# A change to a kernel

A Trainium2 kernel in raw Bass. Each change is traced through the code before it is run; then its result is given, and at the end why.

## The inputs

From the reference program:

~~~python
D_MODEL = 1024
BATCH = 1
SEQ = 2048
DEPTH = 1
CHUNK = 64
CONV_WIDTH = 3
D_CONV = D_MODEL
HEAD_DIM = 64
N_HEADS = D_MODEL // HEAD_DIM
D_RWKV = N_HEADS * HEAD_DIM
DECAY_RANK = 64
AAA_RANK = 64
VMIX_RANK = 32
GATE_RANK = 128
N_EXPERTS = 32
N_GROUPS = 8
EXPERTS_PER_GROUP = N_EXPERTS // N_GROUPS
TOP_K = 2
D_EXPERT = 512
M_BLK = 128
NORM_EPS = 1e-6
LN_X_EPS = 64e-5
N_PLAIN = 3 * D_CONV + 2 * D_MODEL
N_SHIFT = 3 * D_RWKV + DECAY_RANK + AAA_RANK + GATE_RANK
N_IN = N_PLAIN + N_SHIFT
kernel_name = 'hybrid_conv_rwkv7_grouped_moe_trunk'
_drawn_inputs = setup_inputs
def setup_inputs(seed: int = 0) -> dict:
    key = jax.random.key(seed)
    ks = jax.random.split(key, 32)
    f32 = jnp.float32
    nrm = lambda k, shape, scale: jax.random.normal(k, shape, f32) * scale
    inv = lambda n: float(n) ** -0.5
    return {
        'x': nrm(ks[0], (BATCH, SEQ, D_MODEL), 1.0),
        'c': nrm(ks[1], (BATCH, D_MODEL), 1.0),
        'w_ada': nrm(ks[2], (DEPTH, D_MODEL, 6 * D_MODEL), 0.5 * inv(D_MODEL)),
        'b_ada': nrm(ks[3], (DEPTH, 6 * D_MODEL), 0.01),
        'norm1_gain': 1.0 + nrm(ks[4], (DEPTH, D_MODEL), 0.05),
        'norm2_gain': 1.0 + nrm(ks[5], (DEPTH, D_MODEL), 0.05),
        'w_in': nrm(ks[6], (DEPTH, D_MODEL, N_IN), inv(D_MODEL)),
        'token_mu': jax.random.uniform(ks[7], (DEPTH, N_SHIFT), f32),
        'conv_w': nrm(ks[8], (DEPTH, CONV_WIDTH, D_CONV), inv(CONV_WIDTH)),
        'w0': jnp.linspace(-6.0, -1.0, D_RWKV, dtype=f32)[None, :] + nrm(ks[9], (DEPTH, D_RWKV), 0.1),
        'decay_up': nrm(ks[10], (DEPTH, DECAY_RANK, D_RWKV), 0.1 * inv(DECAY_RANK)),
        'a0': nrm(ks[11], (DEPTH, D_RWKV), 0.1),
        'aaa_up': nrm(ks[12], (DEPTH, AAA_RANK, D_RWKV), 0.5 * inv(AAA_RANK)),
        'gate_up': nrm(ks[13], (DEPTH, GATE_RANK, D_RWKV), inv(GATE_RANK)),
        'k_k': 0.85 + nrm(ks[14], (DEPTH, D_RWKV), 0.05),
        'k_a': 1.0 + nrm(ks[15], (DEPTH, D_RWKV), 0.05),
        'r_k': nrm(ks[16], (DEPTH, N_HEADS, HEAD_DIM), 0.1),
        'ln_x_w': 1.0 + nrm(ks[17], (DEPTH, D_RWKV), 0.05),
        'ln_x_b': nrm(ks[18], (DEPTH, D_RWKV), 0.01),
        'vmix_down': nrm(ks[19], (DEPTH - 1, D_MODEL, VMIX_RANK), inv(D_MODEL)),
        'vmix_up': nrm(ks[20], (DEPTH - 1, VMIX_RANK, D_RWKV), inv(VMIX_RANK)),
        'v0': nrm(ks[21], (DEPTH - 1, D_RWKV), 0.1),
        'w_out': nrm(ks[22], (DEPTH, D_MODEL, D_MODEL), inv(D_MODEL)),
        'w_router': nrm(ks[23], (D_MODEL, N_EXPERTS), inv(D_MODEL)),
        'router_bias': nrm(ks[24], (N_EXPERTS,), 0.01),
        'w_expert_in': nrm(ks[25], (DEPTH, N_EXPERTS, D_MODEL, 2 * D_EXPERT), inv(D_MODEL)),
        'w_expert_out': nrm(ks[26], (DEPTH, N_EXPERTS, D_EXPERT, D_MODEL), inv(D_EXPERT)),
        'final_gain': 1.0 + nrm(ks[27], (D_MODEL,), 0.05),
    }
def setup_inputs(seed=0):
    import zlib
    import numpy as np
    out = dict(_drawn_inputs(seed))
    spreads = {}
    factors = {'decay_up': 8.0,
     'a0': 4.535,
     'k_k': 4.097,
     'k_a': 3.375,
     'ln_x_w': 3.959,
     'ln_x_b': 34.188}
    for name, (base, spread) in spreads.items():
        noise = np.random.default_rng([zlib.crc32(name.encode()), seed]).standard_normal(out[name].shape)
        drawn = base * np.exp(spread * noise) if base else spread * noise
        out[name] = __import__('jax').numpy.asarray(drawn.astype(out[name].dtype))
    for name, factor in factors.items():
        out[name] = (out[name] * factor).astype(out[name].dtype)
    return out
~~~

## The kernel

This version passes the check below. Parts that the changes do not touch are left out, as marked.

~~~python
import math
from contextlib import ExitStack
import concourse.bass as bass
from concourse import mybir
F32 = mybir.dt.float32
I32 = mybir.dt.int32
U32 = mybir.dt.uint32
ALU = mybir.AluOpType
ACT = mybir.ActivationFunctionType
AX = mybir.AxisListType
ds = bass.ds
P = 128
D = 1024
KT = D // P
T = 2048
G = 512
NG = T // G
C = 64
NC = G // C
STEPS = KT * NG
NTILE = T // P
# ... lines 22 to 28 left out
NBLK = (T * 2 + NE * (P - 1)) // P
EPS = 1e-6
LNX_EPS = 64e-5
DECAY_SCALE = -math.exp(-0.5)
TINY_SHIFT = 2.0 ** 30
N_PLAIN = 5 * D
RANK_COL = N_PLAIN + 3 * D
COLS = [("k", N_PLAIN + D), ("r", N_PLAIN), ("v", N_PLAIN + 2 * D), ("ch", 2 * D), ("cc", D), ("cb", 0),
        ("ga", 3 * D), ("gb", 4 * D)]
(Q_MUR, Q_MUK, Q_MUV, Q_KK, Q_KA, Q_A0, Q_W0, Q_RK, Q_LNW, Q_LNB, Q_CW0, Q_CW1, Q_CW2, Q_N1, Q_OMR, Q_OMK,
# ... lines 39 to 61 stand in the diff
ON_DVE = [u for u in PLAN if u[0] != "TR"]
def build(nc, io, out):
    ctx = ExitStack()
    with ctx:
        names = """consts_ready c_sig cond_ready par_rows par_T par_ready ada_done ada_row ada_T ada_col
        mod_ready xn_ready rw_in parq_step rank_done rank_carry rank_scaled rank_mixed rank_out rank_saved
        cleared ups_in gate_in wa_in gd_in par_step zdec_done zaaa_done cum_done norm_done center_done
        var_done gup_done bonus_done proj_done sg_ready a_ready carry_saved ksq_ready norm_max rk_ready
        rkbd_ready kk_ready b_ready ch_copied u_carry u_made cb_gated x_done u_done s_done y_done x_copied
        x_begun x_ahead yT_summed Q_near u_copied S_updated S_init yT_copied merged_ready merged_out gram_done
        gram_evac T_seeded Q_half Q_seeded tok_copied wo_in bcast_rows mix_done mixed x1_ready xn2_ready
        logit_done logit_copied aff_ready rank_mm hot_ready idx_mm idx_ready dest_ready blk_ready gu_done
        sig_ready silu_ready act_ready actT_done actT_ready y2_done y_dve y12 x2_ready o_ready shift_scaled
        shifted operands gates branch km_step rn_step P_step hats rs_step yc_step post_step conv_step sumsq
        ln_done rstd tr_done T_act T_dve index_col chain patterns ada_trip pair_go""".split()
        S = {n: ctx.enter_context(nc.semaphore(n)) for n in names}
# ... lines 78 to 86 left out
        def dram(name, shape, dt=F32):
            return nc.dram_tensor(name, shape, dt, kind="Internal").ap()
        rank_s = dram("rank_s", [2, P, T])
        merged_s = dram("merged_s", [D, T])
        x1_s = dram("x1_s", [T, D])
        xn2_s = dram("xn2_s", [T, D])
# ... lines 93 to 96 left out
        PJ = banks[0:2]
        M0, M1 = banks[2], banks[3]
        SA, SB, SC, SD = DUO[0][:, 1, :], DUO[1][:, 0, :], DUO[1][:, 1, :], DUO[0][:, 0, :]
# ... lines 100 to 120 left out
        hT = sb(main, "hT", [P, KT, T])
# ... lines 122 to 160 left out
        AR = [sb(p4, f"AR{x}", [P, NC, 2 * HD]) for x in range(2)]
        LTb = [sb(p4, f"LTb{x}", [P, NC, 2 * HD]) for x in range(2)]
        GKb = [sb(p4, f"GKb{x}", [P, NC, 2 * HD]) for x in range(2)]
        Tm = sb(p4, "Tm", [P, NC, HD])
        Qm = [sb(p4, f"Qm{x}", [P, NC, HD]) for x in range(2)]
        Zm = sb(p4, "Zm", [P, NC, HD])
        Bb = sb(p4, "Bb", [P, NC, HD])
        Kb = sb(p4, "Kb", [P, NC, HD])
        tok = [sb(p4, f"tok{x}", [P, 3, NC, HD]) for x in range(2)]
# ... lines 170 to 173 left out
        Pb = sb(p4, "Pb", [P, NC, C + 1])
# ... lines 175 to 193 left out
        pcs = [sb(p4, f"pcs{x}", [P, NC]) for x in range(2)]
# ... lines 195 to 275 left out
        def last(i):
            return isinstance(i, int)
# ... lines 278 to 294 left out
        def new8(n):
            return isinstance(n, int) and n < NF
# ... lines 297 to 299 left out
        NDV, NTK = len(ON_DVE), len(ON_ACT)
        def wait_gram(eng, i, u):
            eng.wait_ge(S["gram_done"], i * NUSE + use_at[u] + 1)
        def wait_evac(eng, i, u):
            if u in evac_at:
                eng.wait_ge(S["gram_evac"], i * NDV + evac_at[u] + 1)
            else:
                eng.wait_ge(S["tok_copied"], i * NTK + tok_at[u] + 1)
        def bank(u):
            return PAIRS[pair_of(u)][u[2]]
        def first(i):
            return isinstance(i, int) and i == 0
# ... lines 312 to 316 left out
        XB, YB = PJ, (M0, M1)
        X_LAST, Y_LAST = (SD, SA), (SB, SC)
        def prior(i):
            return None if isinstance(i, int) and i == 0 else i - 1
        def prior2(i):
            return None if isinstance(i, int) and i < 2 else i - 2
# ... lines 323 to 325 left out
        def _(sp):
# ... lines 327 to 387 left out
            def load_step(ct, g, final=False):
# ... lines 389 to 396 left out
                if turn:
                    for j in range(6):
                        sp.wait_ge(S["proj_done"], i * 8 + j + 1)
                        load_col(j, ct + 1)
                if prior2(i) is not None:
# ... lines 402 to 409 left out
                if turn:
                    for j in (6, 7):
                        sp.wait_ge(S["proj_done"], i * 8 + j + 1)
# ... lines 413 to 420 left out
            sp.wait_ge(S["proj_done"], 8 * STEPS)
# ... lines 422 to 427 left out
            def load5(n, s):
                if not (isinstance(n, int) and n < 2):
# ... lines 430 to 476 left out
            def load_expert(n, s, stored=None):
# ... lines 478 to 481 left out
                if stored is not None:
# ... lines 483 to 522 left out
        def _(pool):
# ... lines 524 to 535 left out
            def over8(m):
                return m.unsqueeze(1).to_broadcast([P, NC, HD])
            def hat(i, p, M, n):
                pool.wait_ge(S["operands"], i * 5 + 2)
                pool.wait_ge(S["operands"], i * 5 + n)
                nc.gpsimd.tensor_tensor(M[:, :, :], M[:, :, :],
                                        pcs[p][:, :].unsqueeze(2).to_broadcast([P, NC, HD]), ALU.mult)\
                    .then_inc(S["hats"], 1)
            def seeds(i, p):
                wait_evac(pool, i, ("L", 0, 1, 0))
                nc.gpsimd.tensor_tensor(Tm[:, :, :], Tm[:, :, :], over8(idents[:, :]), ALU.add).then_inc(S["T_seeded"], 1)
                wait_evac(pool, i, ("LT", 0, 0, 0))
# ... lines 548 to 557 left out
                wait_gram(pool, i, ("GK", 0, 1, 0))
# ... lines 559 to 586 left out
            def gather(n, s):
                if not (isinstance(n, int) and n < 2):
# ... lines 589 to 620 left out
        def _(pe):
# ... lines 622 to 689 left out
            def zdec(i):
                pe.wait_ge(S["wa_in"], i * 16 + 16)
                pe.wait_ge(S["ups_in"], tile_no(i) * 32 + 32)
                if not first(i):
                    pe.wait_ge(S["tok_copied"], i * NTK)
# ... lines 695 to 698 left out
            def norm(i):
                pe.wait_ge(S["ksq_ready"], i + 1)
                pe.wait_ge(S["a_ready"], i + 1)
                if prior2(i) is not None:
                    pe.wait_ge(S["yT_summed"], i - 1)
# ... lines 704 to 706 left out
            def gup(i):
                pe.wait_ge(S["gd_in"], i * 16 + 16)
                pe.wait_ge(S["gate_in"], tile_no(i) * 16 + 16)
                if prior2(i) is None:
# ... lines 711 to 714 left out
            def bonus(i):
                pe.wait_ge(S["rk_ready"], i + 1)
                pe.wait_ge(S["rkbd_ready"], i + 1)
                if prior2(i) is None:
                    pe.wait_ge(S["norm_max"], i + 1)
                else:
                    pe.wait_ge(S["rs_step"], i * 2 - 3)
                mm(M0[:, :], rkbd[:, :], rk[:, :], start=True, stop=True).then_inc(S["bonus_done"], 1)
            def centred(q, bk=M1):
                pe.wait_ge(S["yT_summed"], q + 1)
                mm(bk[:, :], center[:, :], yT[:, :], start=True, stop=True).then_inc(S["center_done"], 1)
            def variance(q, bk=M0):
                pe.wait_ge(S["yc_step"], q * 2 + 2)
                mm(bk[:, :], ones_bd[:, :], sq[:, :], start=True, stop=True).then_inc(S["var_done"], 1)
            released = [(S["shifted"], 3, 1), (S["shifted"], 3, 2), (S["shifted"], 3, 3), (S["ch_copied"], 1, 1), (S["u_made"], 1, 1),
                        (S["cb_gated"], 1, 1), (S["gates"], 2, 1), (S["gates"], 2, 2)]
# ... lines 731 to 757 stand in the diff
                mm(xb[a][HALF[h], 2 * HD:3 * HD], GKb[p][HALF[a], 4 * h + k, HD:2 * HD], tok[p][HALF[a], 0, 2 * k + h, :],
                   start=True, stop=True).then_inc(S["x_begun"], 1)
            def seq_x(q, c, p, xb=XB):
                if c == 0:
                    pe.wait_ge(S["S_init"], q + 1)
                else:
                    pe.wait_ge(S["S_updated"], q * NC + c)
                    pe.wait_ge(S["u_copied"], q * NC + c)
                pe.sem_inc(S["pair_go"])
                k, a = divmod(c, 2)
                mm(xb[a][HALF[a], 0:HD], GKb[p][HALF[a], 4 * a + k, HD:2 * HD], tok[p][HALF[a], 0, 2 * k + a, :],
                   start=True, stop=False)
                for h in (1 - a, a):
                    ins = mm(xb[h][HALF[h], 0:HD], AR[p][HALF[h], c, HD:2 * HD], St[HALF[h], c % 2, :],
                             start=h != a, stop=True)
                ins.then_inc(S["x_done"], 1)
            def seq_u(q, c, p, xb=XB):
                pe.wait_ge(S["x_copied"], q * NC + c + 1)
                pe.wait_ge(S["x_ahead"], q * NC + c + 1)
                pe.sem_inc(S["pair_go"])
                ha, h = HALF[c % 2], 1 - c % 2
                mm(xb[h][ha, 0:HD], Qm[p][HALF[h], slot_of(c), :], xsb[HALF[h], :], start=True, stop=False)
                for h in range(2):
                    ins = mm(xb[h][ha, 0:HD], Qm[p][HALF[h], slot_of(c), :], xs[HALF[h], :], start=h == c % 2, stop=True)
                ins.then_inc(S["u_done"], 1)
            def seq_sy(q, c, p, xb=XB, yb=YB):
                pe.wait_ge(S["u_copied"], q * NC + c + 1)
                if c:
                    pe.wait_ge(S["S_updated"], q * NC + c)
                elif not (isinstance(q, int) and q == STEPS - 1):
                    pe.wait_ge(S["branch"], q * 3 + 6)
                pe.sem_inc(S["pair_go"])
                k, a = divmod(c, 2)
                ha, cs = HALF[a], slice(c * C, c * C + C)
                for h in range(2):
                    mm(xb[a][HALF[h], HD:2 * HD], tok[p][ha, 2, 2 * k + h, :], tok[p][ha, 0, 2 * k + h, :],
                       start=True, stop=False)
                for h in range(2):
                    ins = mm(xb[a][HALF[h], HD:2 * HD], tok[p][ha, 1, 2 * k + h, :], ut[ha, h, :],
                             start=False, stop=True)
                ins.then_inc(S["s_done"], 1)
                for h in range(2):
                    mm(yb[a][HALF[h], cs], tok[p][ha, 0, 2 * k + h, :], GKb[p][ha, 4 * h + k, 0:HD],
                       start=True, stop=False)
                for h in range(2):
                    mm(yb[a][HALF[h], cs], ut[ha, h, :], LTb[p][ha, 4 * h + k, 0:HD], start=False, stop=h != a)
                for h in range(2):
# ... lines 805 to 811 stand in the diff
                    return [("LT", 0, b, 0)] if lv == 1 else [("T", lv - 1, b, 0)]
                if kind == "T":
                    return [("Z", lv, b, 0)] + ([("Q", lv - 1, b, 0)] if lv > 1 else [])
                if kind == "Q":
                    return [("Z", lv, b, 0)] + ([("Q", lv - 1, b, 0)] if lv > 1 else [])
                return []
            TILES = ((0, 0), (1, 1), (0, 1), (1, 0))
            def turned(kind, lv, p):
                k = lv % 2 * 2
                for b in range(2):
                    cs = slice(2 * (k + b), 2 * (k + b) + 2)
                    rows = (vt[:, P * (k + b):P * (k + b) + P], Bb[:, cs, :].rearrange("p c t -> p (c t)"),
                            Kb[:, cs, :].rearrange("p c t -> p (c t)"))[lv // 2]
                    tr(bank((kind, lv, b, 0))[:, 0:P], rows, ident[:, :]).then_inc(S["gram_done"], 1)
            def four_tiles(kind, lv, turns, p):
                bks = [bank((kind, lv, b, 0)) for b in range(2)]
                for k in range(2 * turns[0], 2 * turns[-1] + 2):
                    for n, (r, o) in enumerate(TILES):
                        rows, half = HALF[r], HALF[o]
                        a, h = (r, o) if kind == "Z" else (o, r)
                        c, e = 2 * k + a, 4 * h + k
                        one, two = bks[r][half, k * HD:k * HD + HD], bks[r][half, k * P:k * P + P]
                        if kind == "L":
                            ins = mm(one, AR[p][rows, c, HD:2 * HD], Bb[rows, c, :], start=True, stop=True)
                        elif kind == "LT":
                            ins = mm(two, Bb[rows, c, :], AR[p][rows, c, :], start=True, stop=True)
                        elif kind == "GK":
                            ins = mm(two, Kb[rows, c, :], AR[p][rows, c, :], start=True, stop=True)
                        elif kind == "Z":
# ... lines 841 to 845 left out
            def two_tiles(lv, p):
                bks = [bank(("Q", lv, b, 0)) for b in range(2)]
# ... lines 848 to 855 left out
            def product(i, p, kind, lv, turns):
                if 0 in turns:
                    reads = [r for b in range(2) for r in operands_of(kind, lv, b)]
                    held = [u for u in PLAN[:use_at[kind, lv, 0, 0]] if pair_of(u) == pair_of((kind, lv))]
                    reads += held[-2:]
                    if kind == "L" and not first(i):
                        pe.wait_ge(S["gram_evac"], i * NDV)
# ... lines 863 to 866 left out
                    if (kind, lv) == ("Z", 1):
                        pe.wait_ge(S["T_seeded"], i + 1)
                    if (kind, lv) == ("T", 1):
                        pe.wait_ge(S["Q_seeded"], i + 1)
                    if kind == "GK":
                        pe.wait_ge(S["operands"], i * 5 + 5)
                    if kind == "TR":
                        pe.wait_ge((S["shifted"], S["hats"], S["hats"])[lv // 2],
                                   (i * 3 + 3, i * 2 + 1, i * 2 + 2)[lv // 2])
                    pe.sem_inc(S["pair_go"])
                if kind == "TR":
                    turned(kind, lv, p)
                elif kind == "Q":
                    two_tiles(lv, p)
                else:
                    four_tiles(kind, lv, turns, p)
            def inverse_and_recurrence(i, p):
                q = prior(i)
                if q is not None:
                    seq_ahead(q, 0, 1 - p)
                pe.wait_ge(S["operands"], i * 5 + 4)
                for what, name, *more in SCHED:
                    if what == "use":
# ... lines 890 to 900 stand in the diff
                proj(i, 4)
            def tail(i, p):
                q = prior2(i)
                if q is not None:
                    pe.wait_ge(S["P_step"], i * 2 + 2)
                    centred(q)
                proj(i, 5)
                if q is not None:
                    variance(q)
                proj(i, 6)
                gup(i)
                proj(i, 7)
# ... lines 913 to 930 stand in the diff
                    pe.wait_ge(SL["mT_in"][s], uses(n) * 16)
                    if not (isinstance(n, int) and n < 2):
                        pe.wait_ge(S["mixed"], n - 1)
                ins = mm(banks[2 * s + j][:, :], mT[:, s, k, :], wo[:, k, j * 512:j * 512 + 512],
# ... lines 935 to 965 stand in the diff
                    out_mm(n, s, j, k)
            def xn_T(n, s):
                pe.wait_ge(S["xn2_ready"], n + 1)
                for half in range(2):
                    if not first(n):
                        pe.wait_ge((S["T_act"], S["T_dve"])[half], NTILE + n)
                    for k in range(4):
                        kk_ = 4 * half + k
                        ins = tr((SA, SB)[half][:, k * P:k * P + P], xn2[:, s, kk_ * P:kk_ * P + P], ident[:, :])
# ... lines 975 to 985 left out
            pe.wait_ge(S["rs_step"], STEPS * 2 - 1)
# ... lines 987 to 1071 left out
        def _(act):
# ... lines 1073 to 1123 left out
            def copy_begun(q, c, xb=XB):
                act.wait_ge(S["x_begun"], q * NC + c + 1)
                hp = HALF[1 - c % 2]
                fn(xsb[hp, :], xb[c % 2][hp, 2 * HD:3 * HD], ACT.Copy, scale=-1.0).then_inc(S["x_ahead"], 1)
            def copy_x(q, c, xb=XB):
                act.wait_ge(S["x_done"], q * NC + c + 1)
                for hp, bk in zip(HALF, xb):
                    ins = fn(xs[hp, :], bk[hp, 0:HD], ACT.Copy, scale=-1.0)
                ins.then_inc(S["x_copied"], 1)
            def copy_u(q, c, xb=XB):
                act.wait_ge(S["u_done"], q * NC + c + 1)
                ha = HALF[c % 2]
                for h in range(2):
                    ins = fn(ut[ha, h, :], xb[h][ha, 0:HD], ACT.Copy)
                ins.then_inc(S["u_copied"], 1)
            def copy_y(q, yb=YB):
                act.wait_ge(S["y_done"], q * NC + NC)
                if not first(q):
                    act.wait_ge(S["merged_ready"], q)
                for hp, bk in zip(HALF, yb):
                    ins = fn(yT[hp, :], bk[hp, :], ACT.Copy)
                ins.then_inc(S["yT_copied"], 1)
# ... lines 1146 to 1149 left out
            def rstd(q, bk=M0):
                act.wait_ge(S["var_done"], q + 1)
                fn(rs[:, :], bk[:, :], ACT.Ln, scale=1.0 / HD, bias=epsc[:, 1:2]).then_inc(S["rs_step"], 1)
                act.wait_ge(S["rs_step"], q * 2 + 1)
                fn(rs[:, :], rs[:, :], ACT.Exp, scale=-0.5).then_inc(S["rs_step"], 1)
            def step(i, p):
                q, q2 = prior(i), prior2(i)
                act.wait_ge(S["par_step"], i + 1)
                if not first(i):
                    act.wait_ge(S["shifted"], i * 3)
                fn(T3[:, :, 0:1], T3[:, :, G:G + 1], ACT.Copy, scale=nz[:, ds(group(i), 1)]).then_inc(S["carry_saved"], 1)
                act.wait_ge(S["carry_saved"], i + 1)
                def scaled(m, q_mu):
                    act.wait_ge(S["proj_done"], i * 8 + m + 1)
                    fn(T3[:, m, 1:G + 1], PJ[m % 2][:, :], ACT.Copy, scale=par[:, q_mu:q_mu + 1])\
                        .then_inc(S["shift_scaled"], 1)
                act.wait_ge(S["zdec_done"], i + 1)
                fn(sg[:, :], SB[:, :], ACT.Sigmoid, bias=par[:, Q_W0:Q_W0 + 1]).then_inc(S["sg_ready"], 1)
                act.wait_ge(S["zaaa_done"], i + 1)
# ... lines 1169 to 1180 stand in the diff
                    act.wait_ge(S["operands"], i * 5 - 2)
                    act.wait_ge(S["operands"], i * 5 - 3)
                fn(Pb[:, :, 1:C + 1], Pinv[:, :].rearrange("p (c t) -> p c t", t=C), ACT.Exp, scale=DECAY_SCALE)\
                    .then_inc(S["P_step"], 1)
                act.wait_ge(S["P_step"], i * 2 + 1)
                fn(Pinv[:, :], Pinv[:, :], ACT.Exp, scale=-DECAY_SCALE).then_inc(S["P_step"], 1)
                act.wait_ge(S["norm_max"], i + 1)
                fn(rn[:, :], rn[:, :], ACT.Ln, scale=TINY_SHIFT).then_inc(S["rn_step"], 1)
                act.wait_ge(S["rn_step"], i * 2 + 1)
                fn(rn[:, :], rn[:, :], ACT.Exp, scale=-0.5, bias=epsc[:, 2:3]).then_inc(S["rn_step"], 1)
                act.wait_ge(S["proj_done"], i * 8 + 4)
                fn(chs[:, :], PJ[1][:, :], ACT.Copy).then_inc(S["ch_copied"], 1)
                if q2 is not None:
                    centre(q2)
                    rstd(q2)
                act.wait_ge(S["proj_done"], i * 8 + 7)
                act.wait_ge(S["u_made"], i + 1)
                fn(chs[:, :], PJ[0][:, :], ACT.Sigmoid).then_inc(S["gates"], 1)
                act.wait_ge(S["proj_done"], i * 8 + 8)
                if q2 is not None:
                    act.wait_ge(S["post_step"], q2 * 4 + 4)
                fn(gg[p][:, :], PJ[1][:, :], ACT.Sigmoid).then_inc(S["gates"], 1)
                def copy_tok(m):
                    u = ("TR", m, 1, 0)
                    k = m % 2 * 2
                    wait_gram(act, i, u)
                    fn(tok[p][:, m // 2, 2 * k:2 * k + 4, :].rearrange("p (b h) t -> p b (h t)", b=2),
                       DUO[pair_of(u)][:, :, 0:P], ACT.Copy).then_inc(S["tok_copied"], 2)
                turned = None
                if q is not None:
# ... lines 1211 to 1217 stand in the diff
                        if name == "u":
                            copy_u(q, more[0])
                    if turned is not None:
                        copy_tok(turned)
# ... lines 1222 to 1242 stand in the diff
            centre(STEPS - 1, SA)
            rstd(STEPS - 1, SB)
            def norm2(n, s):
                act.wait_ge(S["x1_ready"], n + 1)
                if not first(n):
                    act.wait_ge(S["sumsq"], NTILE + n)
                fn(sq5[:, :], x1t[:, s], ACT.Square, accum_out=st5[:, s, 0:1]).then_inc(S["sumsq"], 1)
                act.wait_ge(S["sumsq"], NTILE + n + 1)
                fn(st5[:, s, 1:2], st5[:, s, 0:1], ACT.Ln, scale=1.0 / D, bias=epsc[:, 0:1]).then_inc(S["ln_done"], 1)
# ... lines 1252 to 1271 left out
            def xT_half(n, s):
                act.wait_ge(S["tr_done"], 4 * NTILE + n * 2 + 1)
                if not (isinstance(n, int) and n < 2):
# ... lines 1275 to 1282 left out
            def actT(n, s):
                act.wait_ge(S["actT_done"], n + 1)
                if not (isinstance(n, int) and n < 2):
# ... lines 1286 to 1317 left out
        def _(dve):
# ... lines 1319 to 1335 left out
            for lv in range(7):
                link(V.tensor_scalar(geq[:, lv, :], lx[:, :], float(2 ** lv), None, ALU.is_ge))
            for j, v in enumerate((1.0, 2.0, 64.0)):
                link(V.tensor_scalar(gequ[:, j, :], ux[:, :], v, None, ALU.is_ge))
            for lv in range(1, 6):
                link(V.tensor_tensor(mlev[:, lv - 1, :], geq[:, lv, :], geq[:, lv + 1, :], ALU.subtract))
# ... lines 1342 to 1447 left out
            def S_update(q, c, p, xb=XB):
                dve.wait_ge(S["s_done"], q * NC + c + 1)
                if c:
                    dve.wait_ge(S["S_updated"], q * NC + c)
                V.scalar_tensor_tensor(out=St[:, (c + 1) % 2, :], in0=St[:, c % 2, :], scalar=pcs[p][:, c:c + 1],
                                       in1=xb[c % 2][:, HD:2 * HD], op0=ALU.mult, op1=ALU.add)\
                    .then_inc(S["S_updated"], 1)
            def y_sum(q, yb=YB):
                dve.wait_ge(S["yT_copied"], q + 1)
                for h in range(2):
                    other = by_half(yT[HALF[h], :])[:, 1 - h]
                    ins = V.tensor_tensor(other, other, by_half(yb[1 - h][HALF[h], :])[:, 1 - h], ALU.add)
                ins.then_inc(S["yT_summed"], 1)
            def post(q, p, ks=range(5)):
                if 0 in ks:
                    dve.wait_ge(S["rs_step"], q * 2 + 2)
                    dve.wait_ge(S["yc_step"], q * 2 + 1)
                    V.tensor_tensor(yc[:, :], yc[:, :], rs[:, :], ALU.mult).then_inc(S["post_step"], 1)
                if 1 in ks:
                    dve.wait_ge(S["post_step"], q * 4 + 1)
                    V.tensor_scalar(yc[:, :], yc[:, :], parQ[:, Q_LNW:Q_LNW + 1], parQ[:, Q_LNB:Q_LNB + 1],
                                    ALU.mult, ALU.add).then_inc(S["post_step"], 1)
                if 2 in ks:
                    dve.wait_ge(S["post_step"], q * 4 + 2)
                    V.tensor_tensor(yc[:, :], yc[:, :], bv[p][:, :], ALU.add).then_inc(S["post_step"], 1)
                if 3 in ks:
                    dve.wait_ge(S["post_step"], q * 4 + 3)
                    V.tensor_tensor(yc[:, :], yc[:, :], gg[p][:, :], ALU.mult).then_inc(S["post_step"], 1)
                if 4 in ks:
                    dve.wait_ge(S["post_step"], q * 4 + 4)
                    if not first(q):
                        dve.wait_ge(S["merged_out"], q * 16)
                    V.tensor_tensor(mg[:, :], yc[:, :], conv[p][:, :], ALU.add).then_inc(S["merged_ready"], 1)
            def mixed(i, m, t, q_om):
                dve.wait_ge(S["shift_scaled"], i * 3 + m + 1)
                if m == 2 and not first(i):
                    wait_gram(dve, i - 1, ("TR", 1, 1, 0))
                V.scalar_tensor_tensor(out=t[:, :], in0=PJ[m % 2][:, :], scalar=par[:, q_om:q_om + 1],
                                       in1=T3[:, m, 0:G], op0=ALU.mult, op1=ALU.add).then_inc(S["shifted"], 1)
            def start_seq(q):
                if not first(q):
                    dve.wait_ge(S["S_updated"], q * NC)
# ... lines 1490 to 1492 left out
            def step(i, p):
                q, q2 = prior(i), prior2(i)
                if q is not None:
                    dve.wait_ge(S["par_step"], i)
                    dve.wait_ge(S["gates"], i * 2)
                if q2 is not None:
                    V.tensor_copy(parQ[:, :], PT[:, :, ds(q2 // NG, 1)].rearrange("p a b -> p (a b)"))\
                        .then_inc(S["parq_step"], 1)
                    dve.wait_ge(S["parq_step"], i - 1)
                V.tensor_copy(par[:, :], PT[:, :, ds(i // NG, 1)].rearrange("p a b -> p (a b)"))\
                    .then_inc(S["par_step"], 1)
                dve.wait_ge(S["par_step"], i + 1)
                if not first(i):
# ... lines 1506 to 1511 stand in the diff
                    dve.wait_ge(S["operands"], i * 5)
                V.tensor_tensor_scan(out=Pinv[:, :], data0=run[:, :], data1=sg[:, :], initial=0.0,
                                     op0=ALU.mult, op1=ALU.add).then_inc(S["cum_done"], 1)
                dve.wait_ge(S["a_ready"], i + 1)
                V.tensor_scalar(km[:, :], at[:, :], par[:, Q_KA:Q_KA + 1], par[:, Q_OKA:Q_OKA + 1],
                                ALU.mult, ALU.add).then_inc(S["km_step"], 1)
# ... lines 1518 to 1528 stand in the diff
                dve.wait_ge(S["rn_step"], i * 2 + 2)
                V.scalar_tensor_tensor(out=kk[:, :], in0=kt[:, :], scalar=par[:, Q_KK:Q_KK + 1], in1=rn[:, :],
                                       op0=ALU.mult, op1=ALU.mult).then_inc(S["kk_ready"], 1)
                if q2 is not None:
                    dve.wait_ge(S["y_done"], i * NC - NC)
                    dve.wait_ge(S["S_updated"], i * NC - NC)
                if q is not None:
                    start_seq(q)
                dve.wait_ge(S["P_step"], i * 2 + 1)
# ... lines 1538 to 1555 left out
                dve.wait_ge(S["proj_done"], i * 8 + 5)
# ... lines 1557 to 1566 left out
                dve.wait_ge(S["proj_done"], i * 8 + 6)
                V.tensor_tensor(cg[:, :], PJ[1][:, :], cg[:, :], ALU.mult).then_inc(S["cb_gated"], 1)
                if q2 is not None:
                    post(q2, p)
# ... lines 1571 to 1581 left out
                def evacuate(kind, lv, b):
                    u = (kind, lv, b, 0)
                    wait_gram(dve, i, u)
                    V.tensor_tensor((LTb if kind == "LT" else GKb)[p][:, 4 * b:4 * b + 4, :],
                                    bank(u)[:, :].rearrange("p (c t) -> p c t", t=P),
                                    over(mN[:, :], 4), ALU.mult).then_inc(S["gram_evac"], 1)
                def evacuate_both(kind, lv):
                    u = (kind, lv, 1, 0)
                    wait_gram(dve, i, u)
                    bk = DUO[pair_of(u)][:, :, 0:4 * HD].rearrange("p b (c t) -> p b c t", t=HD)
                    to = {"L": Tm, "Z": Zm, "T": Tm, "Q": Qm[p]}[kind][:, :, :].rearrange("p (b c) t -> p b c t", b=2)
                    if kind in ("L", "Z"):
                        mask = m0s[:, :] if kind == "L" else mlevs[:, lv - 1, :]
# ... lines 1595 to 1598 left out
                    ins.then_inc(S["gram_evac"], 2)
                def half_seeds():
                    dve.wait_ge(S["gram_evac"], i * NDV + evac_at["LT", 0, 1, 0] + 1)
# ... lines 1602 to 1605 left out
                def hop(name, c):
                    if q is not None and name == "sy":
                        S_update(q, c, 1 - p)
                done = None
                for n, (what, name, *more) in enumerate(SCHED):
                    if what == "use" and name != "TR" and 1 in more[1]:
                        if name not in ("LT", "GK"):
                            evacuate_both(name, more[0])
                        else:
                            evacuate(name, more[0], 0)
                            if SCHED[n + 1][0] == "hop":
                                hop(*SCHED[n + 1][1:])
                                done = n + 1
                            evacuate(name, more[0], 1)
                            if name == "LT":
# ... lines 1621 to 1640 stand in the diff
                dve.wait_ge(S["mix_done"], n + 1)
                if not (isinstance(n, int) and n < 2):
                    dve.wait_ge(SL["x1_out"][s], (n // 2) * 16)
                    dve.wait_ge(S["sumsq"], NTILE + n - 1)
                    dve.wait_ge(S["xn2_ready"], n - 1)
                for j in range(2):
                    ins = V.tensor_tensor(x1t[:, s, 512 * j:512 * j + 512], banks[2 * s + j][:, :],
                                          g1b[:, 512 * j:512 * j + 512], ALU.mult)
                ins.then_inc(S["mixed"], 1)
                dve.wait_ge(S["mixed"], n + 1)
                dve.wait_ge(SL["x5_in"][s], uses(n) * 16)
                V.tensor_tensor(x1t[:, s], x1t[:, s], x5[:, s], ALU.add).then_inc(S["x1_ready"], 1)
            def scale5(n, s):
                dve.wait_ge(S["rstd"], NTILE + n + 1)
                if not (isinstance(n, int) and n < 2):
# ... lines 1656 to 1665 left out
            post(STEPS - 1, 1)
# ... lines 1667 to 1766 left out
            def xT_half(n, s):
                dve.wait_ge(S["tr_done"], 4 * NTILE + n * 2 + 2)
                if not (isinstance(n, int) and n < 2):
# ... lines 1770 to 1774 left out
            def swiglu(n, s):
# ... lines 1776 to 1778 left out
                if not (isinstance(n, int) and n < 2):
                    dve.wait_ge(S["actT_done"], n - 1)
                V.tensor_tensor(actb[:, s], banks[1][:, :], gsig[:, s], ALU.mult).then_inc(S["act_ready"], 1)
            def y_half(n, s):
                dve.wait_ge(S["y2_done"], n + 1)
                if not (isinstance(n, int) and n < 2):
# ... lines 1785 to 1833 left out
def kernel(**inputs):
# ... lines 1835 to 1840 left out
    for name in _INS:
        a = _np.ascontiguousarray(inputs[name])
        arrays[f"in_{name}_dram"] = a
        io[name] = nc.dram_tensor(f"in_{name}_dram", a.shape, _mybir.dt.from_np(a.dtype), kind="ExternalInput").ap()
    out = nc.dram_tensor("out_0_dram", (1, T, D), F32, kind="ExternalOutput").ap()
# ... lines 1846 to 1848 left out
~~~

## The check

Each version is built for the chip and then run in the instruction-level simulator with its race detector on. The run must end, and the outputs must be finite and agree with the reference within bounds. A version can fail by a data race, a semaphore race, a deadlock, NaN or inf, wrong values, a read of memory that it has not written, or a refusal by the build. The simulator fills memory that was never written with NaN and refuses most reads of bytes that still belong to an earlier tile.

## Change 1, to the kernel above

~~~diff
--- before.py
+++ after.py
@@ -39,23 +39,20 @@
  Q_OMV, Q_OKA) = range(18)
 NLOAD = 14
 NQ = 18
-def level(lv, hops):
-    return [("Z", lv, (0, 1)), hops[0], ("TR", lv - 1, (0, 1)), hops[1], ("T", lv, (0, 1)), hops[2],
-            ("Q", lv, (0, 1)), hops[3]]
+HALF_NC = NC // 2
 def sched_plan():
-    n = [(kind, c) for c in range(NC) for kind in ("x", "u", "sy")]
-    plan = [("L", 0, (0, 1)), n[0], ("LT", 0, (0,)), n[1], ("LT", 0, (1,)), n[2], ("GK", 0, (0,)), n[3],
-            ("GK", 0, (1,)), n[4]]
-    plan += level(1, [n[5], None, n[6], n[7]])
-    for lv in range(2, 5):
-        plan += level(lv, n[4 * lv:4 * lv + 4])
-    plan += [("Z", 5, (0, 1)), n[20], ("TR", 4, (0, 1)), n[21], ("TR", 5, (0, 1)), n[22], ("Q", 5, (0, 1)), n[23]]
-    return [("hop" if x[0] in ("x", "u", "sy") else "use",) + x for x in plan if x]
+    n = iter([(kind, c) for c in range(HALF_NC) for kind in ("x", "u", "sy")])
+    plan = [("L", 0, (0, 1)), ("LT", 0, (0,)), next(n), ("LT", 0, (1,)), ("GK", 0, (0,)), next(n), ("GK", 0, (1,))]
+    for lv in range(1, 6):
+        plan += [("Z", lv, (0, 1)), next(n), ("TR", lv - 1, (0, 1)), next(n)]
+        plan += [("T", lv, (0, 1)) if lv < 5 else ("TR", 5, (0, 1)), ("Q", lv, (0, 1))]
+    return [("hop" if x[0] in ("x", "u", "sy") else "use",) + x for x in plan]
 SCHED = sched_plan()
 PLAN = [(name, lv, b, 0) for what, name, *more in SCHED if what == "use" and 1 in more[1]
         for lv in more[:1] for b in range(2)]
 NUSE = len(PLAN)
-assert [x[1:] for x in SCHED if x[0] == "hop"] == [(k, c) for c in range(NC) for k in ("x", "u", "sy")]
+assert [x[1:] for x in SCHED if x[0] == "hop"] == [(k, c) for c in range(HALF_NC)
+                                                         for k in ("x", "u", "sy")]
 def pair_of(u):
     return 1 if u[0] in ("LT", "Z", "T") or u[:2] == ("TR", 5) else 0
 ON_ACT = [u for u in PLAN if u[0] == "TR"]
@@ -731,27 +728,33 @@
             def wait_released(j, i):
                 signal, per_step, nth = released[j]
                 pe.wait_ge(signal, i * per_step + nth)
-            def proj(i, j):
+            def proj(i, j, hops={}, p=0):
                 pe.wait_ge(w_in_sem[j], tile_no(i) * 16 + 16)
                 if j >= 2:
                     wait_released(j - 2, i)
                 elif not first(i):
                     wait_released(j + 6, i - 1)
                     if prior2(i) is not None:
-                        pe.wait_ge(S["S_updated"], (i - 1) * NC)
+                        pe.wait_ge(S["S_updated"], (i - 2) * NC + HALF_NC)
                 for k in range(KT):
                     ins = mm(PJ[j % 2][:, :], w[:, j, k, :], hT[:, k, ds(group(i) * G, G)],
                              start=k == 0, stop=k == KT - 1)
-                ins.then_inc(S["proj_done"], 1)
+                    if k == KT - 1:
+                        ins.then_inc(S["proj_done"], 1)
+                    if k in hops:
+                        name, c = hops[k]
+                        {"x": seq_x, "u": seq_u, "sy": seq_sy}[name](i - 2, c, p, X_LAST)
             def seq_ahead(q, c, p, xb=XB):
+                if c == HALF_NC and not (isinstance(q, int) and q == STEPS - 1):
+                    pe.wait_ge(S["gram_evac"], q * NDV + 2 * NDV)
+                    pe.wait_ge(S["tok_copied"], q * NTK + 2 * NTK)
                 if c == 0:
-                    if isinstance(q, int) and q == STEPS - 1:
-                        pe.wait_ge(S["yT_summed"], q)
-                    else:
+                    if xb is XB:
                         pe.wait_ge(S["gates"], q * 2 + 4)
                     pe.wait_ge(S["gram_evac"], q * NDV + NDV)
                     pe.wait_ge(S["tok_copied"], q * NTK + NTK)
                     pe.wait_ge(S["Q_seeded"], q + 1)
+                if c in (0, HALF_NC):
                     pe.sem_inc(S["pair_go"])
                 k, a = divmod(c, 2)
                 h = 1 - a
@@ -805,7 +808,7 @@
                     ins = mm(yb[h][HALF[h], cs], St[HALF[h], c % 2, :], AR[p][HALF[h], c, 0:HD],
                              start=h != a, stop=True)
                 ins.then_inc(S["y_done"], 1)
-                if c + 1 < NC:
+                if c + 1 < NC and not (xb is XB and c + 1 == HALF_NC):
                     seq_ahead(q, c + 1, p, xb)
             def operands_of(kind, lv, b):
                 if kind == "Z":
@@ -890,11 +893,17 @@
                         product(i, p, name, *more)
                     elif q is not None:
                         {"x": seq_x, "u": seq_u, "sy": seq_sy}[name](q, more[0], 1 - p)
-            def head(i):
+            def head(i, p):
                 zdec(i)
                 zaaa(i)
-                proj(i, 0)
-                proj(i, 1)
+                if prior2(i) is None:
+                    proj(i, 0)
+                    proj(i, 1)
+                else:
+                    seq_ahead(i - 2, HALF_NC, p, X_LAST)
+                    late = [(kind, c) for c in range(HALF_NC, NC) for kind in ("x", "u", "sy")]
+                    proj(i, 0, dict(zip(range(1, 7), late[:6])), p)
+                    proj(i, 1, dict(zip(range(2, 8), late[6:])), p)
                 proj(i, 2)
                 norm(i)
                 proj(i, 3)
@@ -913,18 +922,18 @@
                 bonus(i)
                 inverse_and_recurrence(i, p)
             pe.wait_ge(S["cleared"], 5)
-            head(0)
+            head(0, 0)
             tail(0, 0)
-            head(1)
+            head(1, 1)
             tail(1, 1)
-            head(2)
+            head(2, 0)
             with pe.Fori(1, STEPS // 2 - 1) as h:
                 tail(h * 2, 0)
-                head(h * 2 + 1)
+                head(h * 2 + 1, 1)
                 tail(h * 2 + 1, 1)
-                head(h * 2 + 2)
+                head(h * 2 + 2, 0)
             tail(STEPS - 2, 0)
-            head(STEPS - 1)
+            head(STEPS - 1, 1)
             tail(STEPS - 1, 1)
             def out_mm(n, s, j, k):
                 if j == 0 and k == 0:
@@ -935,31 +944,37 @@
                          start=k == 0, stop=k == KT - 1)
                 if j == 1 and k == KT - 1:
                     ins.then_inc(S["mix_done"], 1)
-            pe.wait_ge(S["S_updated"], (STEPS - 1) * NC)
-            pe.wait_ge(S["yT_summed"], STEPS - 1)
+            pe.wait_ge(S["S_updated"], (STEPS - 2) * NC + HALF_NC)
             pe.wait_ge(S["wo_in"], 32)
-            parts = [(0, 0, j, k) for j in range(2) for k in range(KT)] + [(1, 1, 0, k) for k in range(KT)]
+            parts = iter([(0, 0, j, k) for j in range(2) for k in range(KT)]
+                         + [(1, 1, j, k) for j in range(2) for k in range(KT)][:2 * KT - 4])
+            seq_ahead(STEPS - 2, HALF_NC, 0, X_LAST)
+            for c in range(HALF_NC, NC):
+                seq_x(STEPS - 2, c, 0, X_LAST)
+                out_mm(*next(parts))
+                seq_u(STEPS - 2, c, 0, X_LAST)
+                out_mm(*next(parts))
+                seq_sy(STEPS - 2, c, 0, X_LAST)
+                out_mm(*next(parts))
             seq_ahead(STEPS - 1, 0, 1, X_LAST)
             for c in range(NC):
                 seq_x(STEPS - 1, c, 1, X_LAST)
-                out_mm(*parts[3 * c])
+                out_mm(*next(parts))
                 seq_u(STEPS - 1, c, 1, X_LAST)
-                if c == 0:
+                if c == 1:
                     centred(STEPS - 2, M1)
-                if c == 1:
+                if c == 2:
                     variance(STEPS - 2, M1)
-                out_mm(*parts[3 * c + 1])
+                if c == 6:
+                    pe.wait_ge(S["rs_step"], STEPS * 2 - 3)
+                out_mm(*next(parts))
                 seq_sy(STEPS - 1, c, 1, X_LAST, Y_LAST)
-                out_mm(*parts[3 * c + 2])
-            pe.wait_ge(S["rs_step"], STEPS * 2 - 3)
-            for k in range(2):
-                out_mm(1, 1, 1, k)
             pe.wait_ge(S["S_updated"], STEPS * NC)
             centred(STEPS - 1, SA)
-            for k in range(2, 4):
+            for k in range(4, 6):
                 out_mm(1, 1, 1, k)
             variance(STEPS - 1, SB)
-            for k in range(4, KT):
+            for k in range(6, KT):
                 out_mm(1, 1, 1, k)
             def out_half(n, s, j):
                 for k in range(KT):
@@ -1169,12 +1184,24 @@
                 if not first(i):
                     act.wait_ge(S["b_ready"], i)
                 fn(at[:, :], SC[:, :], ACT.Sigmoid, bias=par[:, Q_A0:Q_A0 + 1]).then_inc(S["a_ready"], 1)
+                if q2 is not None:
+                    for c in range(HALF_NC, HALF_NC + 2):
+                        copy_begun(q2, c, X_LAST)
+                        copy_x(q2, c, X_LAST)
+                        copy_u(q2, c, X_LAST)
                 scaled(0, Q_MUK)
                 act.wait_ge(S["shifted"], i * 3 + 1)
                 if not first(i):
                     act.wait_ge(S["branch"], i * 3 - 2)
                 fn(sq[:, :], kt[:, :], ACT.Square, scale=par[:, Q_KK:Q_KK + 1]).then_inc(S["ksq_ready"], 1)
+                if q2 is not None:
+                    for c in range(HALF_NC + 2, NC):
+                        copy_begun(q2, c, X_LAST)
+                        copy_x(q2, c, X_LAST)
+                        copy_u(q2, c, X_LAST)
                 scaled(1, Q_MUR)
+                if q2 is not None:
+                    copy_y(q2)
                 scaled(2, Q_MUV)
                 act.wait_ge(S["cum_done"], i + 1)
                 if not first(i):
@@ -1211,7 +1238,7 @@
                     copy_begun(q, 0)
                 for what, name, *more in SCHED:
                     if what == "hop" and q is not None:
-                        if name == "sy" and more[0] + 1 < NC:
+                        if name == "sy" and more[0] + 1 < HALF_NC:
                             copy_begun(q, more[0] + 1)
                         if name == "x":
                             copy_x(q, more[0])
@@ -1222,21 +1249,25 @@
                         turned = None
                     if what == "use" and name == "TR":
                         turned = more[0]
-                if q is not None:
-                    copy_y(q)
             act.wait_ge(S["cleared"], 5)
             step(0, 0)
             step(1, 1)
             with act.Fori(1, STEPS // 2) as h:
                 step(h * 2, 0)
                 step(h * 2 + 1, 1)
+            for c in range(HALF_NC, NC):
+                copy_begun(STEPS - 2, c, X_LAST)
+                copy_x(STEPS - 2, c, X_LAST)
+                copy_u(STEPS - 2, c, X_LAST)
             for c in range(NC):
                 copy_begun(STEPS - 1, c, X_LAST)
                 copy_x(STEPS - 1, c, X_LAST)
+                if c == 0:
+                    copy_y(STEPS - 2)
                 copy_u(STEPS - 1, c, X_LAST)
-                if c == 0:
+                if c == 1:
                     centre(STEPS - 2, M1)
-                if c == 1:
+                if c == 2:
                     rstd(STEPS - 2, M1)
             copy_y(STEPS - 1, Y_LAST)
             act.wait_ge(S["post_step"], STEPS * 4 - 7)
@@ -1506,6 +1537,9 @@
                     dve.wait_ge(S["bonus_done"], i)
                 V.tensor_scalar(rkbd[:, :], ones_bd[:, :], par[:, Q_RK:Q_RK + 1], None, ALU.mult)\
                     .then_inc(S["rkbd_ready"], 1)
+                if q2 is not None:
+                    for c in range(HALF_NC, HALF_NC + 2):
+                        S_update(q2, c, p, X_LAST)
                 mixed(i, 0, kt, Q_OMK)
                 dve.wait_ge(S["sg_ready"], i + 1)
                 if not first(i):
@@ -1518,11 +1552,16 @@
                 dve.wait_ge(S["km_step"], i * 2 + 1)
                 dve.wait_ge(S["shifted"], i * 3 + 1)
                 V.tensor_tensor(km[:, :], km[:, :], kt[:, :], ALU.mult).then_inc(S["km_step"], 1)
+                if q2 is not None:
+                    for c in range(HALF_NC + 2, NC):
+                        S_update(q2, c, p, X_LAST)
                 mixed(i, 1, rt, Q_OMR)
                 dve.wait_ge(S["shifted"], i * 3 + 2)
                 dve.wait_ge(S["km_step"], i * 2 + 2)
                 dve.wait_ge(S["cum_done"], i + 1)
                 V.tensor_tensor(rk[:, :], rt[:, :], km[:, :], ALU.mult).then_inc(S["rk_ready"], 1)
+                if q2 is not None:
+                    y_sum(q2)
                 mixed(i, 2, vt, Q_OMV)
                 dve.wait_ge(S["norm_done"], i + 1)
                 V.tensor_scalar(rn[:, :], M0[:, :], 1e-24, None, ALU.max).then_inc(S["norm_max"], 1)
@@ -1621,20 +1660,22 @@
                                 half_seeds()
                     if what == "hop" and n != done:
                         hop(name, more[0])
-                if q is not None:
-                    y_sum(q)
             step(0, 0)
             step(1, 1)
             with dve.Fori(1, STEPS // 2) as h:
                 step(h * 2, 0)
                 step(h * 2 + 1, 1)
+            for c in range(HALF_NC, NC):
+                S_update(STEPS - 2, c, 0, X_LAST)
             start_seq(STEPS - 1)
             for c in range(NC):
+                if c == 1:
+                    y_sum(STEPS - 2)
                 S_update(STEPS - 1, c, 1, X_LAST)
                 if c == 0:
                     dve.wait_ge(S["branch"], STEPS * 3)
-                if 2 <= c < 7:
-                    post(STEPS - 2, 0, [c - 2])
+                if 3 <= c:
+                    post(STEPS - 2, 0, [c - 3])
             y_sum(STEPS - 1, Y_LAST)
             dve.wait_ge(S["bcast_rows"], 64)
             def residual(n, s):
~~~

### Trace

1. Hunks in order.
- `sched_plan`: 12 hops (c 0..3) instead of 24; the gram use order is to be compared.
- `proj`: takes hops; waits `S_updated` at `(i - 2) * NC + HALF_NC`; runs `seq_*` in X_LAST = (SD, SA).
- `seq_ahead`: new waits at c == 4; the `yT_summed` wait is dropped for the last step; one more `pair_go`.
- `seq_sy`: no look-ahead from c=3 in XB.
- `head(i, p)`: runs c 4..7 of step i-2 between projection matmuls.
- PE ending: c 4..7 of step 30, then step 31; `parts` becomes an iterator.
- ACT step: copies for c 4..7 and `copy_y(q2)`; ending reordered.
- DVE step: `S_update` for c 4..7 and `y_sum(q2)`; ending reordered.

2. Schedule. Hops: two around LT/GK, two in each of 5 levels, 12 = 4*3, so the assert holds. They run x0,u0 | sy0,x1 | u1,sy1 | x2,u2 | sy2,x3 | u3,sy3. Uses remain L, LT, GK, then Z, TR, T, Q per level, ending Z5, TR4, TR5, Q5, so PLAN, NUSE, NDV and NTK are unchanged. Does ACT still copy TR5 with no hop behind it? `if turned is not None` is tested for every SCHED item, so item Q5 triggers it. DVE looks at `SCHED[n + 1]` after LT(1) and GK(1); both are followed by uses, so it evacuates directly.

3. Cycle inside the inverse? PE: Z1, sy0, TR0, x1, T1. sy0 needs u_copied(0) and `branch` q*3+6 = i*3+3, from before the DVE gram loop. DVE: evacuate Z1, S_update(0). ACT: copy_begun(1) at sy0, copy_x(1), copy_tok(0). PE reaches x1 without needing tok_copied of TR0; Q1 needs it later. No cycle.

4. PJ reuse. At head(i), PJ last held c 0..3 of q=i-2. For i=2 the wait is S_updated >= 4; for i=31 it is 29*8+4=236. S_update(3) follows s_done(3), which follows u_copied(3), so ACT's readers are covered too.

5. SD/SA reuse. `seq_ahead(i-2, 4)` waits gram_evac (i-2)*NDV+2*NDV = i*NDV and tok_copied i*NTK, the full totals of step i-1. Both pair-0 readers are finished. zdec/zaaa use SB/SC, the other pair. Next writer of SD/SA: L of step i. It waits `operands`, which DVE produces after waiting S_updated and y_done at i*NC-NC = (i-1)*8, all of q2. Closed.

6. Same-parity buffers. Step i and q2=i-2 share p, and q2 now reads AR[p], GKb[p], LTb[p], tok[p], Qm[p], pcs[p] during head(i). Are they overwritten early? DVE holds `dve.wait_ge(S["y_done"], i * NC - NC)` and the S_updated twin before operand construction; the exact pcs/AR writes are in left-out lines after `P_step`. tok, LTb, GKb and Qm are written after grams, hence after operands. ACT has itself waited y_done in copy_y(q2) before any copy_tok. Closed on printed lines.

7. Head order, i=2, q2=0. PE: x4,u4,sy4,x5,u5,sy5 after k=1..6 of proj 0, then k=7 increments proj_done. ACT does c 4,5 before `scaled(0)`, which waits proj_done 17; DVE does S_update 4,5 before `mixed(0)`. Matching. proj 1: x6..sy7 after k=2..7. ACT's Square before c=6 waits shifted i*3+1, from mixed(0), already reachable. DVE between mixed(0) and S_update(6) waits sg_ready, a_ready, old operands, km_step and shifted i*3+1, from mixed(0); none needs proj 1. Then ACT scaled(1) needs proj_done 18, issued at k=7. DVE mixed(1), rk, y_sum; ACT scaled(1), copy_y, scaled(2). PE proj 2 needs shifted i*3+1 only, then norm waits yT_summed i-1. Every wait has a producer ahead. The middle Fori trips use the same offsets.

8. Y banks. The halves write columns 0..255 and 256..511 of M0/M1. Does start=True for c=4 destroy the first half? The Trainium skill's PSUM page states that `first_mm` clears bits, not data, and unwritten bytes stay readable. Between the halves only zdec, zaaa (SB/SC) run. norm writes M0 only after yT_summed i-1 = q2+1; centred also waits for it. yT overwrite: copy_y waits merged_ready q2, that is post(i-3), behind centred(i-3). Closed.

9. Interleaved groups. proj accumulates in PJ; hops write SD/SA and M0/M1, different banks, so no `first_mm` clears the open group.

10. State and small buffers. start_seq(i-1) follows S_update(q2,7) on DVE; seq_x(.,0) waits S_init. St slot overwritten by S_update(c) was last read by Y of c-1, which completes before s_done(c): matmuls complete in program order per the Trainium skill's TensorE page. xsb for c=4 is HALF[1], last read by u(2); ACT has since observed u_done(3). xs and ut follow the same x_done/u_done chain.

11. Ending, step 30. The PJ wait is 30*8+4=244; parts 0..11 write PJ (n=0). `seq_ahead(30,4)` waits all 32 steps' evacuations. Then seq_ahead(31,0) writes SD only; its readers finished before sy7 through u_copied, and S_update(6) before x7. SA is first written by seq_x(31,0), behind S_init 32, which follows S_update(30,7). The dropped yT_summed wait is therefore not needed for X. Y of 31 uses SB/SC, evacuated.

12. Parts: 12 + 2*8 = 28 = 16+12; no StopIteration. c=0: 12,13; c=1: 14,15; c=2: 16,17, the first M0 write (n=1, j=0). M0 is still read by y_sum(30) unless ordered: centred(30) at c=1 waits yT_summed 31. Closed.

13. M1: part 24 = (1,1,1,0) is issued right after seq_x(31,6), before `pe.wait_ge(S["rs_step"], STEPS * 2 - 3)`, which stands after seq_u. Does it race ACT's Ln reading M1? ACT runs rstd(30, M1) at c=2 and itself waits rs_step 61 before Exp, then copies c=3..5. seq_x(31,6) waits u_copied for c=5, so Ln is complete. The late wait is redundant, not the only order. centred and variance both in M1: variance waits yc_step 62, after centre's read.

14. Ending cycle? ACT: copy_x(0), copy_y(30), copy_u(0). DVE: S_update(0), then y_sum(30), S_update(1). PE centred at c=1 after u1; ACT centre after copy_u(1); PE variance after u2; ACT rstd after copy_u(2); DVE post 0 at c=3. No backward need. post parts c-3 = 0..4 are all done. The tail k=4,5 and 6,7 completes n=1, including mix_done at k=7.

15. Phase-5 loads: whether mT or wo overlays a buffer of step 30 is in left-out lines. Printed code gates SP on proj_done 8*STEPS; mT tile 0 needs group 0 of ct=7 (step 28), whose post runs in DVE step 30.

16. Weighing: no printed fault was found. Riskiest is reading parity-p operands of step i-2 during step i, closed by DVE's y_done/S_updated waits at (i-1)*NC; next is part 24 on M1, closed through u_copied. The left-out overlay of late buffers is the remaining doubt. The forecast is a pass.

Verdict before the run: it passes the check (chance of passing: 84 in 100).

### Result

The version passed the check. It also gave the right result on a Trainium2 chip.

## Why change 1 passed

A near version deadlocked:

~~~text
DeadlockException: Deadlock detected!
simulate(): machine quiescent with 26 timeline(s) still parked — deadlock:
  core 0 I-352: parked on SemWait { wait: SyncWait { sync_type: semaphore, id: 161, ant_name: Some("merged_ready"), wait_mode: sem_ge_imm, wait_value: Some(31), wait_reg: None }, receive_overhead_ns: 0 }
  core 0 I-6076: parked on SemWait { wait: SyncWait { sync_type: semaphore, id: 164, ant_name: Some("gram_evac"), wait_mode: sem_ge_imm, wait_value: Some(1122), wait_reg: None }, receive_overhead_ns: 12 }
[cut]
~~~

From that version to this one:

~~~diff
--- before.py
+++ after.py
@@ -746,7 +746,7 @@
                         {"x": seq_x, "u": seq_u, "sy": seq_sy}[name](i - 2, c, p, X_LAST)
             def seq_ahead(q, c, p, xb=XB):
-                if xb is X_LAST:
-                    pe.wait_ge(S["gram_evac"], q * NDV + (NDV if c == 0 else 2 * NDV))
-                    pe.wait_ge(S["tok_copied"], q * NTK + (NTK if c == 0 else 2 * NTK))
+                if c == HALF_NC and not (isinstance(q, int) and q == STEPS - 1):
+                    pe.wait_ge(S["gram_evac"], q * NDV + 2 * NDV)
+                    pe.wait_ge(S["tok_copied"], q * NTK + 2 * NTK)
                 if c == 0:
                     if xb is XB:
@@ -755,5 +755,5 @@
                     pe.wait_ge(S["tok_copied"], q * NTK + NTK)
                     pe.wait_ge(S["Q_seeded"], q + 1)
-                if c == 0 or xb is X_LAST:
+                if c in (0, HALF_NC):
                     pe.sem_inc(S["pair_go"])
                 k, a = divmod(c, 2)
~~~

The riskiest place is the new look-ahead that reuses the gram banks SD and SA. It must wait for the gram evacuations of step q+1, but the last step has no successor. The passing code asks this only under `if c == HALF_NC and not (isinstance(q, int) and q == STEPS - 1)`.

PLAN holds 34 uses evacuated by DVE (L 2, LT 2, GK 2, Z 10, T 8, Q 10), so `gram_evac` ends at 32·34 = 1088. For q=30, c=4 the wait is 30·34+68 = 1088. For q=31, c=0 it is 31·34+34 = 1088. Both can be met.

The near version asked `2 * NDV` for every c other than 0 under `xb is X_LAST`. At q=31, c=1 that is 31·34+68 = 1122, exactly the parked value, and nothing increments so far. The `merged_ready` wait for 31 is likely downstream: `post(STEPS - 2, 0, ...)` reaches its last part only at c=7 of DVE's final loop. That unreachable count follows from the code and the message together.

Bank and operand reuse holds too. `dve.wait_ge(S["y_done"], i * NC - NC)` and its `S_updated` twin hold DVE until all of step i-2's hops are finished, before the printed `P_step` wait that leads to the new operands.

The trace in hindsight. The forecast was right. Steps 5, 6, 7 and 11 to 13 decided it.

Step 7 is false in "proj 2 needs shifted i*3+1 only": `proj` also waits `w_in_sem[j]`. Step 8 is false in "Between the halves only zdec, zaaa (SB/SC) run": after sy3 the schedule still issues TR5 and Q5, in the gram banks.

Step 11 counted the q=30 wait as all 32 steps, but no step tested the q=31 exclusion, which the near run shows to be vital. Steps 6 and 15 rested partly on left-out lines. The pass settles the overlay doubt of step 15 for the simulated run, and the separate chip result was right.

To carry over. When a look-ahead wait counts the next step's increments, compute its value for the last step and compare it with the semaphore's final total, for every chunk index that reaches the wait.
